# A change to a kernel

A Trainium2 kernel in raw Bass. Each change is traced through the code before it is run; then its result is given, and at the end why.

## The inputs

From the reference program:

~~~python
D_MODEL = 1024
BATCH = 1
SEQ = 1024
DEPTH = 2
CHUNK = 64
Q_BLOCK = 128
F32 = jnp.float32
HEAD_DIM = 64
N_HEADS_SB = 8
N_HEADS_FOX = 8
FORGET_BIAS = 3.0
N_HEADS_DSA = 16
DSA_LATENT = 192
DSA_ROPE = 64
DSA_KEY_DIM = DSA_ROPE + DSA_LATENT
DSA_V_HEAD = 64
IDX_HEADS = 16
IDX_DIM = 64
IDX_TOPK = 256
IDX_SCALE = (IDX_HEADS * IDX_DIM) ** -0.5
ROPE_THETA = 500000.0
D_FF = 2816
CONV_WIDTH = 3
LN_EPS = 1e-5
ALPHA = (2 * DEPTH) ** 0.25
BETA = (8 * DEPTH) ** -0.25
W_IN_AB = 3 * (N_HEADS_SB + N_HEADS_FOX) * HEAD_DIM + N_HEADS_FOX
W_IN_C = N_HEADS_DSA * DSA_KEY_DIM + DSA_ROPE + DSA_LATENT + IDX_HEADS * IDX_DIM + IDX_DIM + IDX_HEADS
kernel_name = 'hybrid_stickbreak_fox_dsa_convffn'
_drawn_inputs = setup_inputs
def setup_inputs(seed: int = 0) -> dict:
    key = jax.random.key(seed)
    ks = jax.random.split(key, 32)
    nrm = lambda k, shape, scale: jax.random.normal(k, shape, F32) * scale
    offsets = jax.random.randint(ks[1], (BATCH, 1), 0, 4096, dtype=jnp.int32)
    positions = (offsets + jnp.arange(SEQ, dtype=jnp.int32)[None, :]).astype(jnp.int32)
    inp = {'x': nrm(ks[0], (BATCH, SEQ, D_MODEL), 1.0), 'positions': positions}
    d_in = D_MODEL ** -0.5
    inp['l0_w_in'] = nrm(ks[2], (D_MODEL, W_IN_AB), d_in)
    inp['l0_b_f'] = FORGET_BIAS + nrm(ks[3], (N_HEADS_FOX,), 0.1)
    inp['l0_w_o'] = nrm(ks[4], (D_MODEL, D_MODEL), d_in * BETA)
    inp['l0_ln1_g'] = 1.0 + nrm(ks[5], (D_MODEL,), 0.02)
    inp['l0_ln1_b'] = nrm(ks[6], (D_MODEL,), 0.02)
    inp['l0_w_up'] = nrm(ks[7], (D_MODEL, 2 * D_FF), d_in)
    inp['l0_conv_w'] = nrm(ks[8], (CONV_WIDTH, D_FF), CONV_WIDTH ** -0.5)
    inp['l0_conv_b'] = nrm(ks[9], (D_FF,), 0.02)
    inp['l0_w_down'] = nrm(ks[10], (D_FF, D_MODEL), D_FF ** -0.5 * BETA)
    inp['l0_ln2_g'] = 1.0 + nrm(ks[11], (D_MODEL,), 0.02)
    inp['l0_ln2_b'] = nrm(ks[12], (D_MODEL,), 0.02)
    inp['l1_w_in'] = nrm(ks[13], (D_MODEL, W_IN_C), d_in)
    inp['l1_w_uv'] = nrm(ks[14], (N_HEADS_DSA, DSA_LATENT, DSA_V_HEAD), DSA_LATENT ** -0.5)
    inp['l1_w_o'] = nrm(ks[15], (N_HEADS_DSA * DSA_V_HEAD, D_MODEL), (N_HEADS_DSA * DSA_V_HEAD) ** -0.5 * BETA)
    inp['l1_ln1_g'] = 1.0 + nrm(ks[16], (D_MODEL,), 0.02)
    inp['l1_ln1_b'] = nrm(ks[17], (D_MODEL,), 0.02)
    inp['l1_w_up'] = nrm(ks[18], (D_MODEL, 2 * D_FF), d_in)
    inp['l1_conv_w'] = nrm(ks[19], (CONV_WIDTH, D_FF), CONV_WIDTH ** -0.5)
    inp['l1_conv_b'] = nrm(ks[20], (D_FF,), 0.02)
    inp['l1_w_down'] = nrm(ks[21], (D_FF, D_MODEL), D_FF ** -0.5 * BETA)
    inp['l1_ln2_g'] = 1.0 + nrm(ks[22], (D_MODEL,), 0.02)
    inp['l1_ln2_b'] = nrm(ks[23], (D_MODEL,), 0.02)
    return inp
def setup_inputs(seed=0):
    import zlib
    import numpy as np
    out = dict(_drawn_inputs(seed))
    spreads = {}
    factors = {'l0_b_f': 64.0,
     'l0_conv_b': 8.0,
     'l0_ln2_g': 2.688,
     'l1_ln1_g': 2.785,
     'l1_ln1_b': 2.782,
     'l1_conv_b': 8.0,
     'l1_ln2_g': 7.971,
     'l1_ln2_b': 8.211}
    for name, (base, spread) in spreads.items():
        noise = np.random.default_rng([zlib.crc32(name.encode()), seed]).standard_normal(out[name].shape)
        drawn = base * np.exp(spread * noise) if base else spread * noise
        out[name] = __import__('jax').numpy.asarray(drawn.astype(out[name].dtype))
    for name, factor in factors.items():
        out[name] = (out[name] * factor).astype(out[name].dtype)
    return out
~~~

## The kernel

This version passes the check below. Parts that the changes do not touch are left out, as marked.

~~~python
import numpy as np
from contextlib import ExitStack
import concourse.bass as bass
from concourse import mybir
F32 = mybir.dt.float32
BF16 = mybir.dt.bfloat16
I32 = mybir.dt.int32
ALU = mybir.AluOpType
ACT = mybir.ActivationFunctionType
AX = mybir.AxisListType
P = 128
D_MODEL = 1024
SEQ = 1024
DEPTH = 2
KT = D_MODEL // P
TB = SEQ // P
HALF = SEQ // 2
CHUNK = 64
HEAD_DIM = 64
N_SB = 8
N_FOX = 8
N_PAIRS = (N_SB + N_FOX) // 2
N_DSA = 16
LATENT = 192
ROPE = 64
# ... lines 26 to 29 left out
IDX_SCALE = float(IDX_HEADS * IDX_DIM) ** -0.5
SB_SCALE = float(HEAD_DIM) ** -0.5
DSA_SCALE = float(KEY_DIM) ** -0.5
THETA = 500000.0
D_FF = 2816
FT = D_FF // P
ALPHA = float((2 * DEPTH) ** 0.25)
LN_EPS = 1e-5
MASKED = -1e30
# ... lines 39 to 45 stand in the diff
def query_block(t):
    return TB - 1 - t % TB
# ... lines 48 to 50 left out
def since(first, n):
    return first + max(n, 0)
def before(pair, step, back):
    return (pair, step - back) if step >= back else (pair - 1, step - back + STEPS)
def trailing(pair, slot, kind, prev, lag, after_turn=None):
# ... lines 56 to 62 left out
def wait_if(eng, semaphore, value):
    if not isinstance(value, int) or value > 0:
        eng.wait_ge(semaphore, value)
def wait_apart(eng, always, *waits):
    values = [(s, v if isinstance(v, int) else eng.to_reg(v)) for s, v in waits]
    eng.wait_ge(*always)
    for s, v in values:
        wait_if(eng, s, v)
class Feed:
    def __init__(self, uses, used, dram, pieces, iters, counted=True):
        self.dram, self.pieces, self.iters = dram, pieces, iters
        self.base, self.used_base = dict(uses), dict(used)
        self.order, self.per_iter = [], {s: 0 for s in range(SLOTS)}
        for slot, _ in pieces:
            self.order.append(self.per_iter[slot])
            self.per_iter[slot] += 1
        for s in range(SLOTS):
            uses[s] += iters * self.per_iter[s]
            if counted:
                used[s] += iters * self.per_iter[s]
    def slot(self, n):
        return self.pieces[n][0]
    def use(self, n, i):
        slot = self.slot(n)
        return self.base[slot] + i * self.per_iter[slot] + self.order[n]
    def used(self, n, i):
        slot = self.slot(n)
        return self.used_base[slot] + i * self.per_iter[slot] + self.order[n]
def program(nc, t_in, out):
    with ExitStack() as ctx:
        start = (nc.sbuf_base + 63) // 64 * 64
        KB = 1024
# ... lines 95 to 107 left out
        def sem(name):
            layer_sems.append(nc.alloc_semaphore(name))
            return layer_sems[-1]
# ... lines 111 to 115 left out
        ident = keep("ident", [P, P], F32)
# ... lines 117 to 119 left out
        ln_mv = keep("ln_mv", [P, TB, 2], F32)
        ln_rstd = keep("ln_rstd", [P, TB], F32)
        ln_shift = keep("ln_shift", [P, TB], F32)
# ... lines 123 to 131 left out
        w_hi = [wroom(f"w_hi{s}", [P, KT * P], BF16) for s in range(SLOTS)]
        w_lo = [wroom(f"w_lo{s}", [P, KT * P], BF16) for s in range(SLOTS)]
        xt_hi = wroom("xt_hi", [P, KT, SEQ], BF16)
        xt_lo = wroom("xt_lo", [P, KT, SEQ], BF16)
        res_at = wroom.at
        x_res = wroom("x_res", [P, TB, D_MODEL], F32)
        arena = wroom.at
        ps = ctx.enter_context(nc.psum_tensor("ps", [P, 8, 512], F32))
        def banks(b):
            return ps[:, b:b + 2, :].rearrange("p a n -> p (a n)")
        w_loaded = [sem(f"w_loaded{s}") for s in range(SLOTS)]
        w_cast = [sem(f"w_cast{s}") for s in range(SLOTS)]
        w_split = [sem(f"w_split{s}") for s in range(SLOTS)]
        w_used = [sem(f"w_used{s}") for s in range(SLOTS)]
        layer_sems.clear()
        uses = {s: 0 for s in range(SLOTS)}
        used = {s: 0 for s in range(SLOTS)}
        feed_qkv = Feed(uses, used, lambda n, i: t_in["l0_qkv"][3 * i + n], [(0, 1024), (1, 1024), (2, 1024)],
                        N_PAIRS, counted=False)
# ... lines 151 to 174 stand in the diff
            sp.dma_start(w_stage[slot][:, 0:cols], feed.dram(n, i)).then_inc(w_loaded[slot], 16)
        def load_first(sp, feed):
            for n in range(len(feed.pieces)):
                if feed.order[n] == 0:
                    load_piece(sp, feed, n, 0)
        def load_rest(sp, feed):
            for n in range(len(feed.pieces)):
                if feed.order[n] > 0:
                    load_piece(sp, feed, n, 0)
            if feed.iters > 1:
                with sp.Fori(1, feed.iters) as i:
                    for n in range(len(feed.pieces)):
                        load_piece(sp, feed, n, i)
# ... lines 188 to 196 left out
        def split_first(pool, feed, ns=range(SLOTS)):
            for n in range(len(feed.pieces)):
                if feed.order[n] == 0 and feed.slot(n) in ns:
                    split_piece(pool, feed, n, 0)
# ... lines 201 to 208 left out
        def products(pe, feed, n, i, bank, act_hi, act_lo, k0, k1, first, last):
            slot = feed.slot(n)
            pe.wait_ge(w_split[slot], feed.use(n, i) + 1)
            for k in range(k0, k1):
                wh = w_hi[slot][:, (k - k0) * P:(k - k0 + 1) * P]
                wl = w_lo[slot][:, (k - k0) * P:(k - k0 + 1) * P]
                for m, (w, a) in enumerate(((wh, act_hi), (wh, act_lo), (wl, act_hi))):
                    for h in range(2):
                        mm = pe.matmul(ps[:, bank + h, :], w, a[:, k, h * HALF:(h + 1) * HALF],
# ... lines 218 to 238 stand in the diff
                wh, wl = w_hi[slot][:, k * P:(k + 1) * P], w_lo[slot][:, k * P:(k + 1) * P]
                for m, (w, a) in enumerate(((wh, xt_hi), (wh, xt_lo), (wl, xt_hi))):
                    mm = pe.matmul(ps[:, bank + h, :], w, a[:, k, h * HALF:(h + 1) * HALF],
                                   start=(k == 0 and m == 0), stop=(k == KT - 1 and m == 2))
            return mm
# ... lines 244 to 267 left out
        room = Room(arena)
# ... lines 269 to 392 left out
        room = Room(arena)
        mix_hi = room("mix_hi", [P, KT, SEQ], BF16)
        mix_lo = room("mix_lo", [P, KT, SEQ], BF16)
# ... lines 396 to 409 left out
        s_sfree = sem("score_bank_read")
# ... lines 411 to 415 left out
        s_pv, s_oh, s_ol = sem("pv_ready"), sem("mix_hi_written"), sem("mix_lo_written")
# ... lines 417 to 503 left out
            def turn(self, pe, pair, t, weights, ready, in_parts):
                pe.wait_ge(weights, ready)
                for n, j0, m in batch_list(t):
                    wait_if(pe, self.lo, BATCHES * pair + n - 1)
                    for j in range(m):
                        dst, cols = ps[:, 5 + n % 2, j * P:(j + 1) * P], slice((j0 + j) * P, (j0 + j + 1) * P)
                        if in_parts:
                            for a, part in enumerate(self.parts[t % 4]):
                                mm = pe.matmul(dst, part[:, cols], ident_b[:, :], start=(a == 0), stop=(a == 1))
                        else:
                            mm = pe.transpose(dst, self.prob[t % 4][:, cols], ident[:, :])
                    mm.then_inc(self.made, 1)
# ... lines 516 to 534 left out
        parts0 = [[sb(f"prob_{n}{b}", [P, SEQ], BF16, z_at[b] + 2 * KB * a) for a, n in enumerate(("hi", "lo"))]
                  for b in range(4)]
# ... lines 537 to 544 left out
        def pair_tensor(pe, pair, kind, prev, project):
            for slot in slots_of(kind, prev, 5):
# ... lines 547 to 573 left out
                for part, cuts in enumerate((((0, 3), (0, 1)), ((3, TB), (1, TB // 2)))):
# ... lines 575 to 581 left out
                    if part == 0:
                        pe.wait_ge(turning.lo, BATCHES * p + batches_through(4 * group + 3))
                        wait_if(pe, s_ol, 4 * p + group)
                    for j in range(*cuts[g]):
                        qs = max(0, j - 4) * P if g == 0 else j * P
                        ends = j == (TB, TB // 2)[g] - 1
                        for m, (v, pt) in enumerate(((v_hi, pt_hi), (v_lo, pt_hi), (v_hi, pt_lo))):
                            mm = pe.matmul(ps[hh * 64:hh * 64 + 64, 7, qs:512], v[:, j, hh * 64:hh * 64 + 64],
                                           pt[g][:, j, qs:512], start=(j == 0 and m == 0),
                                           stop=(ends and m == 2), skip_group_check=True)
# ... lines 592 to 599 stand in the diff
                if kind_then == "sb":
                    turning.turn(pe, p, t, s_wsb, STEPS * p + t + 1, False)
                elif kind_then == "fox":
                    turning.turn(pe, p, t, s_wfox, STEPS * (p - N_SB // 2) + t + 1, True)
# ... lines 604 to 828 left out
        def heads_vector(dve):
# ... lines 830 to 841 left out
                make_current_v(dve, hh, 0)
# ... lines 843 to 1024 stand in the diff
            conv = [room(f"conv{a}_{tag}", [P, SEQ], F32) for a in range(2)]
            conv_w = sb(f"conv_w_{tag}", [P, FT * 4], F32, 2560)
            assert keep.at <= 2560
            s_cw, s_zero = sem(f"{tag}_conv_w"), sem(f"{tag}_gate_pad")
            s_gt, s_cv, s_ge, s_hm, s_hh, s_hl = [sem(f"{tag}_{n}") for n in
                ("gate_copied", "conv_step", "gelu", "hidden", "hidden_hi", "hidden_lo")]
            def sync_program(sp):
                sp.dma_start(conv_w[:, :], conv_rows).then_inc(s_cw, 16)
                load_rest(sp, feed)
                load_first(sp, next_feed)
            def gpsimd_program(pool):
                for a in range(2):
                    pool.memset(gate[a][:, 0:2], 0.0).then_inc(s_zero, 1)
# ... lines 1038 to 1045 stand in the diff
                        products(pe, feed, 2 * a, i, 4 * a, xt_hi, xt_lo, 0, KT, True, True)
                        pe.wait_ge(s_hm, 2 * i - 1 + a)
                        products(pe, feed, 2 * a + 1, i, 4 * a + 2, xt_hi, xt_lo, 0, KT, True, True)
            def scalar_program(act):
                with act.Fori(0, feed.iters) as i:
                    for a in range(2):
                        act.wait_ge(w_used[2 * a], feed.used(2 * a, i) + 1)
                        act.wait_ge(s_cv, 3 * (2 * i))
                        act.activation(gate[a][:, 2:SEQ + 2], banks(4 * a), ACT.Copy).then_inc(s_gt, 1)
# ... lines 1055 to 1058 left out
            def vector_program(dve):
                dve.wait_ge(s_cw, 16)
                dve.wait_ge(s_zero, 2)
                with dve.Fori(0, feed.iters) as i:
                    for a in range(2):
# ... lines 1064 to 1068 left out
                        dve.tensor_scalar(conv[a][:, :], gate[a][:, 0:SEQ], tap(0), tap(3), ALU.mult,
                                          ALU.add).then_inc(s_cv, 1)
                        dve.wait_ge(s_cv, 3 * m + 1)
                        dve.scalar_tensor_tensor(conv[a][:, :], gate[a][:, 1:SEQ + 1], tap(1), conv[a][:, :],
                                                 ALU.mult, ALU.add).then_inc(s_cv, 1)
                        dve.wait_ge(s_cv, 3 * m + 2)
                        dve.scalar_tensor_tensor(conv[a][:, :], gate[a][:, 2:SEQ + 2], tap(2), conv[a][:, :],
                                                 ALU.mult, ALU.add).then_inc(s_cv, 1)
                        dve.wait_ge(s_ge, m + 1)
                        dve.wait_ge(w_used[2 * a + 1], feed.used(2 * a + 1, i) + 1)
                        dve.tensor_tensor(conv[a][:, :], conv[a][:, :], banks(4 * a + 2), ALU.mult).then_inc(s_hm, 1)
                        dve.wait_ge(s_hh, m + 1)
# ... lines 1081 to 1096 stand in the diff
        picky = [i for i in range(TB) if (i + 1) * P > TOPK]
        sc_at = {i: at_of[i] - at_of[picky[0]] for i in picky}
        room = Room(arena)
# ... lines 1100 to 1136 left out
        def index_sync(sp):
            for t, tab in ((0, rope_i), (2, rope_q)):
                for c in range(2):
                    rows = P if t == 0 else ROPE
                    sp.dma_start(tab[c][0:rows, :], tables[t + c][0:rows, :]).then_inc(s_tl5, 16)
# ... lines 1142 to 1145 left out
        def index_gpsimd(pool):
            split_rest(pool, feed_small)
# ... lines 1148 to 1169 stand in the diff
                    pe.wait_ge(s_f5, 4 * i + r)
                    if r == 2:
# ... lines 1172 to 1294 left out
        room = Room(after_score)
# ... lines 1296 to 1409 left out
        room = Room(arena + 8 * KB + 2 * TB * LATENT * 2 + (sum(span) * 2 + 31) // 32 * 32)
# ... lines 1411 to 1420 left out
        t_qk, t_mx, t_nm, t_ex, t_ri, t_w = [sem(n) for n in
            ("lat_scores", "lat_masked_max", "lat_neg_max", "lat_exp", "lat_inverse", "lat_weights")]
# ... lines 1423 to 1458 left out
        s_up, s_uph, s_upl = sem("up_projected"), sem("up_hi_written"), sem("up_lo_written")
# ... lines 1460 to 1465 left out
        def latent_tensor(pe, pair, kind, prev):
            for slot in slots_of(kind, prev, 7):
# ... lines 1468 to 1483 left out
                for part, cuts in enumerate((((0, 2), (0, 1)), ((2, 4), (1, 2)), ((4, TB), (2, TB // 2)))):
# ... lines 1485 to 1495 left out
                    for ct, parts in enumerate((((val_hi, low_cols, 0), (val_hi, low_cols, 1),
# ... lines 1497 to 1499 left out
                        if part == 0 and ct == 1:
                            wait_if(pe, s_upl, 4 * p + group)
                        for j in range(*cuts[g]):
                            qs = max(0, j - 4) * P if g == 0 else j * P
                            ends = j == (TB, TB // 2)[g] - 1
                            for m, (v, cols, hi_or_lo) in enumerate(parts):
                                mm = pe.matmul(dst[0:cols.stop - cols.start, qs:512], v[:, j, cols],
                                               pt7[g][:, hi_or_lo, j, qs:512], start=(j == 0 and m == 0),
                                               stop=(ends and m == len(parts) - 1), skip_group_check=True)
# ... lines 1509 to 1516 stand in the diff
                found = group_in(slot, 5, pair, kind, prev)
# ... lines 1518 to 1639 left out
        def attend_tensor(pe):
            pe.wait_ge(s_cp, 4 * feed_q.iters)
# ... lines 1642 to 1644 left out
        def attend_vector(dve):
            dve.wait_ge(s_ql, 4 * feed_q.iters)
            dve.wait_ge(s_hide, 2 * TB - len(picky))
            all_latent_pairs(dve, latent_vector)
        up1, up1_sems = feed_forward_up("up1", feed_up1, t_in["l1_conv"], feed_down1)
        run_phases(
# ... lines 1651 to 1661 stand in the diff
def rotary_order():
    return np.array(list(range(0, 8)) + list(range(16, 40)) + list(range(8, 16)) + list(range(40, 64)))
def rope_row_constants():
    rows = np.zeros((P, 4), np.float32)
# ... lines 1666 to 1675 left out
def kernel(**inputs):
# ... lines 1677 to 1687 left out
    s = tiles(w[:, :3072])
# ... lines 1689 to 1695 stand in the diff
    c3 = c2 + IDX_HEADS * IDX_DIM
# ... lines 1697 to 1704 left out
    d["l1_v128"] = tiles(lat[:, :P])[0]
    d["l1_v64w"] = tiles(np.concatenate([lat[:, P:], w[:, c4:]], 1), 80)[0]
    uv = np.zeros((2, P, N_DSA, 64), np.float32)
# ... lines 1708 to 1720 stand in the diff
    nc = bacc.Bacc("TRN2", target_bir_lowering=False, num_devices=1)
    arrays, t_in = {}, {}
    for name, v in d.items():
        arrays[f"in_{name}"] = v
        t_in[name] = nc.dram_tensor(f"in_{name}", v.shape, mybir.dt.from_np(v.dtype), kind="ExternalInput").ap()
# ... lines 1726 to 1729 left out
~~~

## The check

Each version is built for the chip and then run in the instruction-level simulator with its race detector on. The run must end, and the outputs must be finite and agree with the reference within bounds. A version can fail by a data race, a semaphore race, a deadlock, NaN or inf, wrong values, a read of memory that it has not written, or a refusal by the build. The simulator fills memory that was never written with NaN and refuses most reads of bytes that still belong to an earlier tile.

## Change 1, to the kernel above

~~~diff
--- before.py
+++ after.py
@@ -39,7 +39,10 @@
 HIDDEN_SCORE = -1e38
 TAKEN_SCORE = -3e38
 SLOTS = 4
-DOWN_CUT = [(0, 6), (6, 12), (12, 17), (17, 22)]
+LATE_BLOCKS = list(range(TB // 2, TB))
+EARLY_BLOCKS = list(range(TB // 2))
+BLOCKS = LATE_BLOCKS + EARLY_BLOCKS
+GROUP = TB // 2
 STEPS = 16
 TURN_LAG = {"sb": 3, "fox": 4, "latent": 4}
 assert SEQ % P == 0 and D_FF % P == 0 and N_DSA == 2 * N_PAIRS
@@ -151,24 +154,21 @@
         def strips(name, per_body, iters):
             return Feed(uses, used, lambda n, i: t_in[name][per_body * i + n],
                         [(n, KT * P) for n in range(per_body)], iters)
-        def down(name):
-            def dram(n, i):
-                a, b = DOWN_CUT[n % 4]
-                return t_in[name][2 * i + n // 4][:, a * P:b * P]
-            return Feed(uses, used, dram,
-                        [(n % 4, (DOWN_CUT[n % 4][1] - DOWN_CUT[n % 4][0]) * P) for n in range(8)], KT // 2)
-        feed_o0 = strips("l0_o", 4, 2)
+        def row_tiles(name, tiles):
+            return Feed(uses, used, lambda n, i: t_in[name][n % tiles],
+                        [(n % SLOTS, D_MODEL) for n in range(2 * tiles)], 1)
+        feed_o0 = row_tiles("l0_o", KT)
         feed_up0 = strips("l0_up", 4, FT // 2)
-        feed_down0 = down("l0_down")
+        feed_down0 = row_tiles("l0_down", FT)
         small_cols = [1024, 1024, 1024, 1024, KT * 80]
         small_names = ["l1_kidx", "l1_klat0", "l1_klat1", "l1_v128", "l1_v64w"]
         feed_small = Feed(uses, used, lambda n, i: t_in[small_names[n]],
                           [(s, c) for s, c in zip([0, 1, 2, 3, 0], small_cols)], 1)
         feed_qidx = strips("l1_qidx", 4, 2)
         feed_q = strips("l1_q", 4, 8)
-        feed_o1 = strips("l1_o", 4, 2)
+        feed_o1 = row_tiles("l1_o", KT)
         feed_up1 = strips("l1_up", 4, FT // 2)
-        feed_down1 = down("l1_down")
+        feed_down1 = row_tiles("l1_down", FT)
         def load_piece(sp, feed, n, i):
             slot, cols = feed.pieces[n]
             sp.wait_ge(w_split[slot], feed.use(n, i))
@@ -218,21 +218,24 @@
                                        start=(first and k == k0 and m == 0),
                                        stop=(last and k == k1 - 1 and m == 2))
             mm.then_inc(w_used[slot], 1)
-        def product_tile(pe, feed, act_hi, act_lo, k):
-            slot = feed.slot(0)
-            wh, wl = w_hi[slot][:, k * P:(k + 1) * P], w_lo[slot][:, k * P:(k + 1) * P]
-            for m, (w, a) in enumerate(((wh, act_hi), (wh, act_lo), (wl, act_hi))):
+        def row_product(pe, feed, n, bank, act_hi, act_lo, b, k, tiles):
+            slot = feed.slot(n)
+            rows = slice(b * P, (b + 1) * P)
+            for m, (a, w) in enumerate(((act_hi, w_hi), (act_hi, w_lo), (act_lo, w_hi))):
                 for h in range(2):
-                    mm = pe.matmul(ps[:, h, :], w, a[:, k, h * HALF:(h + 1) * HALF],
-                                   start=(k == 0 and m == 0), stop=(k == KT - 1 and m == 2))
+                    mm = pe.matmul(ps[:, bank + h, :], a[:, k, rows], w[slot][:, h * HALF:(h + 1) * HALF],
+                                   start=(k == 0 and m == 0), stop=(k == tiles - 1 and m == 2))
             return mm
-        def start_product(pe, slot, feed, act_hi, act_lo, tiles_ready, banks_read):
-            if 1 <= slot < KT:
-                if slot == 1:
-                    pe.wait_ge(w_split[feed.slot(0)], feed.use(0, 0) + 1)
+        def opening_product(pe, slot, first_slot, feed, act_hi, act_lo, tiles_ready, banks_read):
+            unit = slot - first_slot
+            if 0 <= unit < 2 * SLOTS:
+                n, j = unit // 2, unit % 2
+                if unit == 0:
                     pe.wait_ge(*tiles_ready)
                     pe.wait_ge(*banks_read)
-                product_tile(pe, feed, act_hi, act_lo, slot - 1)
+                if j == 0:
+                    pe.wait_ge(w_split[feed.slot(n)], feed.use(n, 0) + 1)
+                row_product(pe, feed, n, 2 * j, act_hi, act_lo, LATE_BLOCKS[j], n, KT)
         def product_part(pe, feed, n, h, ks):
             slot, bank = feed.slot(n), 2 * n
             for k in ks:
@@ -592,8 +595,8 @@
                     if part == 1:
                         mm.then_inc(s_pv, 1)
                 if not kind:
-                    start_product(pe, slot, feed_o0, mix_hi, mix_lo, (s_ol, 4 * (N_PAIRS - 1)),
-                                  (s_sfree, STEPS * N_PAIRS))
+                    opening_product(pe, slot, 1, feed_o0, mix_hi, mix_lo, (s_ol, 4 * (N_PAIRS - 1)),
+                                    (s_sfree, STEPS * N_PAIRS))
                 kind_then, p, t = trailing(pair, slot, kind, prev, None, 0)
                 if prev is None and kind_then and t == 0:
                     pe.wait_ge(s_pjl, 6)
@@ -843,182 +846,230 @@
             all_pairs(dve, pair_vector)
         opening = phase(start_sync, start_gpsimd, start_tensor, start_scalar, start_vector)
         heads = phase(heads_sync, heads_gpsimd, heads_tensor, heads_scalar, heads_vector)
-        def back_and_norm(tag, feed, act_hi, act_lo, cuts, names, free_at, next_feed, load_x=None, final=None,
-                          after=None, meanwhile=None, started=None):
-            pps = len(cuts)
-            body = len(feed.pieces) // pps
+        def back_and_norm(tag, feed, tiles, act_hi, act_lo, names, free_at, bank_of, next_feed, early, load_x=None,
+                          final=None, after=None, started=None):
             room = Room(free_at)
-            yt = [room(f"yt{b}_{tag}", [P, SEQ], F32) for b in range(2)]
-            ln_stats = room(f"ln_stats_{tag}", [P, TB, KT * 6], F32)
+            ln_stats = room(f"ln_stats_{tag}", [P, TB, 2 * 6], F32)
             g_rows = room(f"g_rows_{tag}", [P, D_MODEL], F32)
             b_rows = room(f"b_rows_{tag}", [P, D_MODEL], F32)
             s_gb, s_x = sem(f"{tag}_gb_loaded"), sem(f"{tag}_x_loaded")
-            s_yt, s_yT, s_acc = sem(f"{tag}_yt_written"), sem(f"{tag}_yt_transposed"), sem(f"{tag}_accumulated")
-            s_st, s_mv, s_sd, s_rs = [sem(f"{tag}_{n}") for n in ("stats", "moments", "deviation", "rstd")]
-            s_n, s_g, s_b = sem(f"{tag}_normed"), sem(f"{tag}_scaled"), sem(f"{tag}_shifted")
-            s_bv = sem(f"{tag}_shifted_by_vector") if final is not None else None
+            s_blk, s_acc = sem(f"{tag}_block_done"), sem(f"{tag}_accumulated")
+            s_st, s_mv, s_ve, s_sd, s_rs = [sem(f"{tag}_{n}") for n in
+                ("stats", "moments", "variance", "deviation", "rstd")]
+            s_g, s_b = sem(f"{tag}_scaled"), sem(f"{tag}_shifted")
             s_nt, s_nh, s_nl = sem(f"{tag}_norm_transposed"), sem(f"{tag}_norm_hi"), sem(f"{tag}_norm_lo")
             s_out = sem(f"{tag}_stored")
-            def col_slice(strip):
-                return bass.ds(strip * P, P)
+            tail = tiles - SLOTS
+            def block_done(eng, g, j):
+                n = g * tiles + tiles - 1
+                if j < GROUP - 1:
+                    eng.wait_ge(s_blk, (GROUP - 1) * g + j + 1)
+                else:
+                    eng.wait_ge(w_used[feed.slot(n)], feed.used(n, 0) + 1)
+            def turn_banks(i):
+                if i < GROUP:
+                    return bank_of[i % 2], bank_of[i % 2] + 1
+                return (bank_of[0], bank_of[1]) if i % 2 == 0 else (bank_of[2], bank_of[3])
+            def turned_views(i):
+                lo_bank, hi_bank = turn_banks(i)
+                cols = slice(BLOCKS[i] * P, (BLOCKS[i] + 1) * P)
+                for h, bank in enumerate((lo_bank, hi_bank)):
+                    ks = slice(4 * h, 4 * h + 4)
+                    yield xt_hi[:, ks, cols], xt_lo[:, ks, cols], ps[:, bank, :].rearrange("p (k n) -> p k n", k=4)
             def sync_program(sp):
                 if started:
                     sp.wait_ge(*started)
-                if load_x is not None:
-                    sp.dma_start(x_res[:, :, :], load_x).then_inc(s_x, 16)
-                load_rest(sp, feed)
+                for n in range(SLOTS, 2 * SLOTS):
+                    load_piece(sp, feed, n, 0)
+                    if load_x is not None:
+                        b = BLOCKS[n - SLOTS]
+                        sp.dma_start(x_res[:, b, :], load_x[:, b, :]).then_inc(s_x, 16)
                 if after:
                     sp.wait_ge(after["hidden_lo"], FT)
                 sp.dma_start(g_rows[:, :], names[0]).then_inc(s_gb, 16)
                 sp.dma_start(b_rows[:, :], names[1]).then_inc(s_gb, 16)
+                for n in range(2 * SLOTS, 2 * tiles):
+                    load_piece(sp, feed, n, 0)
+                    if load_x is not None and n < 3 * SLOTS:
+                        b = BLOCKS[n - SLOTS]
+                        sp.dma_start(x_res[:, b, :], load_x[:, b, :]).then_inc(s_x, 16)
                 if next_feed is not None:
                     load_first(sp, next_feed)
                 if final is not None:
-                    for b in range(TB):
-                        sp.wait_ge(s_bv if b % 2 else s_b, b // 2 + 1)
+                    for i, b in enumerate(BLOCKS):
+                        sp.wait_ge(s_b, i + 1)
                         sp.dma_start(final[b], x_res[:, b, :]).then_inc(s_out, 16)
                     sp.wait_ge(s_out, 16 * TB)
             def gpsimd_program(pool):
                 split_rest(pool, feed)
                 if next_feed is not None:
-                    split_first(pool, next_feed, (0, 1))
-                pool.wait_ge(s_gb, 32)
-                for b in range(0, TB, 1 if final is None else 2):
-                    pool.wait_ge(s_g, b + 1)
-                    pool.tensor_tensor(x_res[:, b, :], x_res[:, b, :], b_rows[:, :], ALU.add).then_inc(s_b, 1)
-                if next_feed is not None:
-                    split_first(pool, next_feed, (2, 3))
+                    split_first(pool, next_feed)
             def tensor_program(pe):
-                def turn(i, r):
-                    strip = body * i + r
-                    pe.wait_ge(s_yt, strip + 1)
-                    wait_if(pe, s_acc, 2 * (strip - 1))
-                    for b in range(TB):
-                        mm = pe.transpose(ps[:, 4 + 2 * (r % 2) + b // 4, b % 4 * P:(b % 4 + 1) * P],
-                                          yt[r % 2][:, b * P:(b + 1) * P], ident[:, :])
-                    mm.then_inc(s_yT, 1)
-                def strip_pair(i, first):
-                    for r in range(body):
-                        if not first or r >= 2:
-                            pe.wait_ge(s_yt, since(body * i, r - 1))
-                        for c, (a, b) in enumerate(cuts):
-                            if after and first and r == 0:
-                                pe.wait_ge(after["hidden_lo"], b)
-                                if c == 0:
-                                    pe.wait_ge(after["gate_copied"], FT - 1)
-                            if started and first and r == 0:
-                                pe.wait_ge(*started)
-                                product_tile(pe, feed, act_hi, act_lo, KT - 1).then_inc(w_used[feed.slot(0)], 1)
+                def tile(g, n, js):
+                    piece = g * tiles + n
+                    if js[0] == 0:
+                        pe.wait_ge(w_split[feed.slot(piece)], feed.use(piece, 0) + 1)
+                    for j in js:
+                        if after and g == 0 and n == 0:
+                            if j < 2:
+                                pe.wait_ge(after["gate_copied"], FT - 1 + j)
                             else:
-                                products(pe, feed, r * pps + c, i, 2 * (r % 2), act_hi, act_lo, a, b,
-                                         c == 0, c == pps - 1)
-                        if r:
-                            turn(i, r - 1)
-                    turn(i, body - 1)
-                strip_pair(0, True)
-                with pe.Fori(1, feed.iters) as i:
-                    strip_pair(i, False)
-                if final is None:
-                    for b in range(TB):
-                        pe.wait_ge(s_b, b + 1)
-                        pe.wait_ge(s_nl, max(2 * (b - 1), 0))
-                        for k in range(KT):
-                            mm = pe.transpose(ps[:, 4 + 2 * (b % 2) + k // 4, k % 4 * P:(k % 4 + 1) * P],
-                                              x_res[:, b, k * P:(k + 1) * P], ident[:, :])
-                        mm.then_inc(s_nt, 1)
-                        if meanwhile:
-                            meanwhile(pe, b, s_nl)
-                    if not meanwhile:
-                        pe.wait_ge(s_nl, 2 * TB)
+                                pe.wait_ge(after["up_read"], FT - 3 + j)
+                        if after and g == 0 and j == 0:
+                            pe.wait_ge(after["hidden_lo"], n + 1)
+                        if g == 1 and n == 0:
+                            pe.wait_ge(s_acc, j + 1)
+                        mm = row_product(pe, feed, piece, bank_of[j], act_hi, act_lo, BLOCKS[GROUP * g + j], n, tiles)
+                        if j == GROUP - 1:
+                            mm.then_inc(w_used[feed.slot(piece)], 1)
+                        elif n == tiles - 1:
+                            mm.then_inc(s_blk, 1)
+                def turn(i):
+                    pe.wait_ge(s_b, i + 1)
+                    if i == 0:
+                        pe.wait_ge(s_acc, GROUP + 1)
+                    elif i == 2:
+                        pe.wait_ge(s_acc, GROUP + 2)
+                    elif i == GROUP + 1:
+                        pe.wait_ge(s_acc, 2 * GROUP)
+                    freed = {1: 1, 2: 0, 3: 2, 4: 4, 5: 0, 6: 5, 7: 6}.get(i, 0)
+                    if freed:
+                        pe.wait_ge(s_nl, 2 * freed)
+                    for k in range(KT):
+                        mm = pe.transpose(ps[:, turn_banks(i)[k // 4], k % 4 * P:(k % 4 + 1) * P],
+                                          x_res[:, BLOCKS[i], k * P:(k + 1) * P], ident[:, :])
+                    mm.then_inc(s_nt, 1)
+                if started:
+                    pe.wait_ge(*started)
+                else:
+                    for n in range(SLOTS):
+                        tile(0, n, (0, 1))
+                for n in range(SLOTS):
+                    tile(0, n, (2, 3))
+                for n in range(SLOTS, tiles):
+                    tile(0, n, range(GROUP))
+                for n in range(tail):
+                    tile(1, n, range(GROUP))
+                for j in range(GROUP):
+                    for n in range(tail, tiles):
+                        tile(1, n, (j,))
+                        if early and n == tail + 1 and j in (1, 2):
+                            turn(2 * (j - 1))
+                    if early and j in (1, 2):
+                        turn(2 * j - 1)
+                if not early:
+                    return
+                def unit(n, h, ks):
+                    early(pe, n, h, ks)
+                for n in range(4):
+                    if n == 0:
+                        pe.wait_ge(s_nl, 2 * GROUP)
+                    pe.wait_ge(s_acc, GROUP + 1 + bank_of.index(2 * n))
+                    unit(n, 1, range(0, 4))
+                    if n == 3:
+                        turn(GROUP + 2)
+                    unit(n, 1, range(4, KT))
+                    if n in (1, 2):
+                        turn(GROUP + n - 1)
+                turn(GROUP + 3)
+                pe.wait_ge(s_nl, 2 * TB)
+                for n in range(4):
+                    unit(n, 0, range(KT))
             def scalar_program(act):
-                with act.Fori(0, feed.iters) as i:
-                    for r in range(body):
-                        n = r * pps + pps - 1
-                        act.wait_ge(w_used[feed.slot(n)], feed.used(n, i) + 1)
-                        act.wait_ge(s_yT, since(body * i, r - 1))
-                        act.activation(yt[r % 2][:, :], banks(2 * (r % 2)), ACT.Copy).then_inc(s_yt, 1)
-                act.wait_ge(s_mv, TB + 1)
-                act.activation(ln_rstd[:, :], ln_rstd[:, :], ACT.Sqrt).then_inc(s_sd, 1)
-                act.wait_ge(s_rs, 2)
-                def norm(b):
-                    act.activation(x_res[:, b, :], x_res[:, b, :], ACT.Identity, scale=ln_rstd[:, b:b + 1],
-                                   bias=ln_shift[:, b:b + 1]).then_inc(s_n, 1)
-                ahead = 3 if final is None else TB
-                for b in range(ahead):
-                    norm(b)
-                if final is None:
-                    for b in range(TB):
-                        act.wait_ge(s_nt, b + 1)
-                        if b + ahead < TB:
-                            norm(b + ahead)
-                        for h in range(2):
-                            act.activation(xt_hi[:, 4 * h:4 * h + 4, b * P:(b + 1) * P],
-                                           ps[:, 4 + 2 * (b % 2) + h, :].rearrange("p (k n) -> p k n", k=4),
-                                           ACT.Copy).then_inc(s_nh, 1)
+                def deviation(i):
+                    cell = ln_rstd[:, BLOCKS[i]:BLOCKS[i] + 1]
+                    act.wait_ge(s_ve, i + 1)
+                    act.activation(cell, cell, ACT.Sqrt).then_inc(s_sd, 1)
+                def highs(i):
+                    act.wait_ge(s_nt, i + 1)
+                    for hi, _, src in turned_views(i):
+                        act.activation(hi, src, ACT.Copy).then_inc(s_nh, 1)
+                for i in range(GROUP):
+                    deviation(i)
+                if not early:
+                    for i in range(GROUP, TB):
+                        deviation(i)
+                    return
+                deviation(GROUP)
+                highs(0)
+                deviation(GROUP + 1)
+                highs(1)
+                highs(2)
+                deviation(GROUP + 2)
+                highs(3)
+                deviation(GROUP + 3)
+                for i in range(GROUP, TB):
+                    highs(i)
             def vector_program(dve):
-                if load_x is not None:
-                    dve.wait_ge(s_x, 16)
-                with dve.Fori(0, feed.iters) as i:
-                    for r in range(body):
-                        dve.wait_ge(s_yT, body * i + r + 1)
-                        for h in range(2):
-                            cell = x_res[:, 4 * h:4 * h + 4, col_slice(body * i + r)]
-                            dve.scalar_tensor_tensor(
-                                cell, cell, ALPHA,
-                                ps[:, 4 + 2 * (r % 2) + h, :].rearrange("p (b n) -> p b n", b=4),
-                                ALU.mult, ALU.add).then_inc(s_acc, 1)
-                        wait_apart(dve, (s_acc, 2), (s_acc, 2 * (body * i + r + 1)))
-                        for b in range(TB):
-                            dve.bn_stats(ln_stats[:, b, bass.ds(6 * (body * i + r), 6)],
-                                         x_res[:, b, col_slice(body * i + r)]).then_inc(s_st, 1)
-                dve.wait_ge(s_st, TB * KT)
-                for b in range(TB):
+                def accumulate(i):
+                    g, j, b = i // GROUP, i % GROUP, BLOCKS[i]
+                    block_done(dve, g, j)
+                    if load_x is not None:
+                        dve.wait_ge(s_x, 16 * (i + 1))
+                    dve.scalar_tensor_tensor(x_res[:, b, :], x_res[:, b, :], ALPHA, banks(bank_of[j]), ALU.mult,
+                                             ALU.add).then_inc(s_acc, 1)
+                    dve.wait_ge(s_acc, i + 1)
+                    for h in range(2):
+                        dve.bn_stats(ln_stats[:, b, 6 * h:6 * h + 6],
+                                     x_res[:, b, h * HALF:(h + 1) * HALF]).then_inc(s_st, 1)
+                    dve.wait_ge(s_st, 2 * i + 2)
                     dve.bn_aggr(ln_mv[:, b, :], ln_stats[:, b, :]).then_inc(s_mv, 1)
-                dve.wait_ge(s_mv, TB)
-                dve.tensor_scalar(ln_rstd[:, :], ln_mv[:, :, 1], LN_EPS, None, ALU.add).then_inc(s_mv, 1)
-                dve.wait_ge(s_sd, 1)
-                dve.reciprocal(ln_rstd[:, :], ln_rstd[:, :]).then_inc(s_rs, 1)
-                dve.wait_ge(s_rs, 1)
-                dve.scalar_tensor_tensor(ln_shift[:, :], ln_mv[:, :, 0], -1.0, ln_rstd[:, :], ALU.mult,
-                                         ALU.mult).then_inc(s_rs, 1)
-                dve.wait_ge(s_gb, 32)
-                def lows(b):
-                    for h in range(2):
-                        dve.wait_ge(s_nh, 2 * b + h + 1)
-                        dve.tensor_tensor(xt_lo[:, 4 * h:4 * h + 4, b * P:(b + 1) * P],
-                                          ps[:, 4 + 2 * (b % 2) + h, :].rearrange("p (k n) -> p k n", k=4),
-                                          xt_hi[:, 4 * h:4 * h + 4, b * P:(b + 1) * P],
-                                          ALU.subtract).then_inc(s_nl, 1)
-                for b in range(TB):
-                    dve.wait_ge(s_n, b + 1)
-                    dve.tensor_tensor(x_res[:, b, :], x_res[:, b, :], g_rows[:, :], ALU.mult).then_inc(s_g, 1)
-                    if final is not None and b % 2:
-                        dve.wait_ge(s_g, b + 1)
-                        dve.tensor_tensor(x_res[:, b, :], x_res[:, b, :], b_rows[:, :], ALU.add).then_inc(s_bv, 1)
-                    if final is None and b >= 2:
-                        lows(b - 2)
-                if final is None:
-                    lows(TB - 2)
-                    lows(TB - 1)
+                    dve.wait_ge(s_mv, i + 1)
+                    dve.tensor_scalar(ln_rstd[:, b:b + 1], ln_mv[:, b, 1:2], LN_EPS, None, ALU.add).then_inc(s_ve, 1)
+                def normalize(i):
+                    b = BLOCKS[i]
+                    if i == 0:
+                        dve.wait_ge(s_gb, 32)
+                    dve.scalar_tensor_tensor(x_res[:, b, :], x_res[:, b, :], ln_mv[:, b, 0:1], g_rows[:, :],
+                                             ALU.subtract, ALU.mult).then_inc(s_g, 1)
+                    dve.wait_ge(s_sd, i + 1)
+                    dve.reciprocal(ln_rstd[:, b:b + 1], ln_rstd[:, b:b + 1]).then_inc(s_rs, 1)
+                    dve.wait_ge(s_g, i + 1)
+                    dve.wait_ge(s_rs, i + 1)
+                    dve.scalar_tensor_tensor(x_res[:, b, :], x_res[:, b, :], ln_rstd[:, b:b + 1], b_rows[:, :],
+                                             ALU.mult, ALU.add).then_inc(s_b, 1)
+                def lows(i):
+                    for h, (hi, lo, src) in enumerate(turned_views(i)):
+                        dve.wait_ge(s_nh, 2 * i + h + 1)
+                        dve.tensor_tensor(lo, src, hi, ALU.subtract).then_inc(s_nl, 1)
+                for i in range(GROUP):
+                    accumulate(i)
+                for i in range(GROUP):
+                    normalize(i)
+                if not early:
+                    for i in range(GROUP, TB):
+                        accumulate(i)
+                        normalize(i)
+                    return
+                accumulate(GROUP)
+                lows(0)
+                accumulate(GROUP + 1)
+                lows(1)
+                lows(2)
+                accumulate(GROUP + 2)
+                lows(3)
+                normalize(GROUP)
+                accumulate(GROUP + 3)
+                normalize(GROUP + 1)
+                lows(GROUP)
+                normalize(GROUP + 2)
+                lows(GROUP + 1)
+                normalize(GROUP + 3)
+                lows(GROUP + 2)
+                lows(GROUP + 3)
             return phase(sync_program, gpsimd_program, tensor_program, scalar_program, vector_program)
         hroom = Room(arena)
         hid_hi = hroom("hid_hi", [P, FT, SEQ], BF16)
         hid_lo = hroom("hid_lo", [P, FT, SEQ], BF16)
         after_hid = hroom.at
         def early_strips(feed):
-            parts = {4: (0, range(0, 4)), 5: (0, range(4, 8)), 6: (1, range(0, 4)), 7: (1, range(4, 8))}
-            def meanwhile(pe, b, norm_lo):
-                if b in parts:
-                    n, ks = parts[b]
-                    if ks[0] == 0:
-                        pe.wait_ge(w_split[feed.slot(n)], feed.use(n, 0) + 1)
-                    pe.wait_ge(norm_lo, TB)
-                    product_part(pe, feed, n, 0, ks)
-                if b == TB - 1:
-                    pe.wait_ge(norm_lo, 2 * TB)
-                    for n in range(2):
-                        product_part(pe, feed, n, 1, range(KT)).then_inc(w_used[feed.slot(n)], 1)
-            return meanwhile
+            def unit(pe, n, h, ks):
+                if h == 1 and ks[0] == 0:
+                    pe.wait_ge(w_split[feed.slot(n)], feed.use(n, 0) + 1)
+                mm = product_part(pe, feed, n, h, ks)
+                if h == 0 and ks[-1] == KT - 1:
+                    mm.then_inc(w_used[feed.slot(n)], 1)
+            return unit
         def feed_forward_up(tag, feed, conv_rows, next_feed):
             room = Room(after_hid)
             gate = [room(f"gate{a}_{tag}", [P, SEQ + 2], F32) for a in range(2)]
@@ -1038,8 +1089,6 @@
                 split_rest(pool, feed)
                 split_first(pool, next_feed)
             def tensor_program(pe):
-                products(pe, feed, 2, 0, 4, xt_hi, xt_lo, 0, KT, True, True)
-                products(pe, feed, 3, 0, 6, xt_hi, xt_lo, 0, KT, True, True)
                 with pe.Fori(1, feed.iters) as i:
                     for a in range(2):
                         pe.wait_ge(s_gt, 2 * i - 1 + a)
@@ -1081,16 +1130,36 @@
                         dve.tensor_tensor(hid_lo[:, m, :], conv[a][:, :], hid_hi[:, m, :],
                                           ALU.subtract).then_inc(s_hl, 1)
             programs = phase(sync_program, gpsimd_program, tensor_program, scalar_program, vector_program)
-            return programs, dict(hidden_lo=s_hl, gate_copied=s_gt)
+            return programs, dict(hidden_lo=s_hl, gate_copied=s_gt, up_read=s_hm)
+        def v_blocks(pe, feed, n, cols, bank, blocks):
+            slot = feed.slot(n)
+            for b in blocks:
+                for k in range(KT):
+                    for m, (a, w) in enumerate(((xt_hi, w_hi), (xt_lo, w_hi), (xt_hi, w_lo))):
+                        mm = pe.matmul(ps[:, bank + b // 4, b % 4 * cols:(b % 4 + 1) * cols],
+                                       a[:, k, b * P:(b + 1) * P], w[slot][:, k * cols:(k + 1) * cols],
+                                       start=(k == 0 and m == 0), stop=(k == KT - 1 and m == 2))
+            return mm
+        def early_small(feed):
+            def unit(pe, n, h, ks):
+                if h == 1 and ks[0] == 0:
+                    pe.wait_ge(w_split[feed.slot(n)], feed.use(n, 0) + 1)
+                if n < 3:
+                    mm = product_part(pe, feed, n, h, ks)
+                else:
+                    mm = v_blocks(pe, feed, n, P, 6, [4 * h + k // 2 for k in ks if k % 2 == 0])
+                if h == 0 and ks[-1] == KT - 1:
+                    mm.then_inc(w_used[feed.slot(n)], 1)
+            return unit
         up0, up0_sems = feed_forward_up("up0", feed_up0, t_in["l0_conv"], feed_down0)
         run_phases(
             opening, heads,
-            back_and_norm("o0", feed_o0, mix_hi, mix_lo, [(0, KT)], (t_in["l0_ln1_g"], t_in["l0_ln1_b"]),
-                          arena + 32 * KB, feed_up0, load_x=t_in["x"], meanwhile=early_strips(feed_up0),
+            back_and_norm("o0", feed_o0, KT, mix_hi, mix_lo, (t_in["l0_ln1_g"], t_in["l0_ln1_b"]),
+                          arena + 32 * KB, (0, 2, 4, 6), feed_up0, early_strips(feed_up0), load_x=t_in["x"],
                           started=(s_ol, 4 * N_PAIRS)),
             up0,
-            back_and_norm("dn0", feed_down0, hid_hi, hid_lo, DOWN_CUT, (t_in["l0_ln2_g"], t_in["l0_ln2_b"]),
-                          after_hid, feed_small, after=up0_sems))
+            back_and_norm("dn0", feed_down0, FT, hid_hi, hid_lo, (t_in["l0_ln2_g"], t_in["l0_ln2_b"]),
+                          after_hid, (0, 4, 2, 6), feed_small, early_small(feed_small), after=up0_sems))
         clear_sems()
         span = [(i + 1) * P for i in range(TB)]
         at_of = [sum(span[:i]) for i in range(TB)]
@@ -1148,22 +1217,10 @@
             split_first(pool, feed_qidx)
             split_rest(pool, feed_qidx)
             split_first(pool, feed_q)
-        def v_strip(pe, n, cols, bank):
-            slot = feed_small.slot(n)
-            pe.wait_ge(w_split[slot], feed_small.use(n, 0) + 1)
-            for b in range(TB):
-                for k in range(KT):
-                    for m, (a, w) in enumerate(((xt_hi, w_hi), (xt_lo, w_hi), (xt_hi, w_lo))):
-                        mm = pe.matmul(ps[:, bank + b // 4, b % 4 * cols:(b % 4 + 1) * cols],
-                                       a[:, k, b * P:(b + 1) * P], w[slot][:, k * cols:(k + 1) * cols],
-                                       start=(k == 0 and m == 0), stop=(k == KT - 1 and m == 2))
-            mm.then_inc(w_used[slot], 1)
         def index_tensor(pe):
-            for n in range(3):
-                products(pe, feed_small, n, 0, 2 * n, xt_hi, xt_lo, 0, KT, True, True)
-            v_strip(pe, 3, P, 6)
+            pe.wait_ge(w_split[feed_small.slot(4)], feed_small.use(4, 0) + 1)
             pe.wait_ge(s_f5, 1)
-            v_strip(pe, 4, 80, 0)
+            v_blocks(pe, feed_small, 4, 80, 0, range(TB)).then_inc(w_used[feed_small.slot(4)], 1)
             pe.wait_ge(s_f5, 3)
             with pe.Fori(0, feed_qidx.iters) as i:
                 for r in range(4):
@@ -1509,8 +1566,8 @@
                     if part == 2:
                         mm.then_inc(t_pv, 1)
                 if not kind:
-                    start_product(pe, slot, feed_o1, xt_hi, xt_lo, (s_upl, 4 * (N_PAIRS - 1)),
-                                  (t_mx, STEPS * N_PAIRS))
+                    opening_product(pe, slot, 2, feed_o1, xt_hi, xt_lo, (s_upl, 4 * (N_PAIRS - 1)),
+                                    (t_mx, STEPS * N_PAIRS))
                 turned, p, t = trailing(pair, slot, kind, prev, None, 0)
                 if turned:
                     turn_parts(pe, p, t)
@@ -1651,11 +1708,11 @@
             phase(index_sync, index_gpsimd, index_tensor, index_scalar, index_vector),
             phase(topk_sync, topk_gpsimd, topk_tensor, topk_scalar, topk_vector),
             phase(attend_sync, attend_gpsimd, attend_tensor, attend_scalar, attend_vector),
-            back_and_norm("o1", feed_o1, xt_hi, xt_lo, [(0, KT)], (t_in["l1_ln1_g"], t_in["l1_ln1_b"]),
-                          arena, feed_up1, meanwhile=early_strips(feed_up1), started=(s_upl, 4 * N_PAIRS)),
+            back_and_norm("o1", feed_o1, KT, xt_hi, xt_lo, (t_in["l1_ln1_g"], t_in["l1_ln1_b"]),
+                          arena, (0, 2, 4, 6), feed_up1, early_strips(feed_up1), started=(s_upl, 4 * N_PAIRS)),
             up1,
-            back_and_norm("dn1", feed_down1, hid_hi, hid_lo, DOWN_CUT, (t_in["l1_ln2_g"], t_in["l1_ln2_b"]),
-                          after_hid, None, final=out, after=up1_sems))
+            back_and_norm("dn1", feed_down1, FT, hid_hi, hid_lo, (t_in["l1_ln2_g"], t_in["l1_ln2_b"]),
+                          after_hid, (0, 4, 2, 6), None, None, final=out, after=up1_sems))
 def tiles(w, cols=P):
     k, n = w.shape
     return np.ascontiguousarray(w.reshape(k // P, P, n // cols, cols).transpose(2, 1, 0, 3).reshape(n // cols, P, -1))
@@ -1689,7 +1746,7 @@
     d["l0_qkv"] = c(s.reshape(2, 3, 4, P, -1).transpose(0, 2, 1, 3, 4).reshape(24, P, -1))
     d["l0_wf"] = c(w[:, 3072:].reshape(KT, P, 8).transpose(1, 0, 2))
     d["l0_bf"] = c(a["l0_b_f"].reshape(8, 1))
-    d["l0_o"] = tiles(a["l0_w_o"])
+    d["l0_o"] = c(a["l0_w_o"].reshape(KT, P, D_MODEL))
     w = a["l1_w_in"]
     c0 = N_DSA * KEY_DIM
     c2 = c0 + ROPE + LATENT
@@ -1708,13 +1765,13 @@
     wuv = a["l1_w_uv"].transpose(1, 0, 2)
     uv[0], uv[1, :64], uv[1, 64:] = wuv[:P], wuv[P:], wuv[P:]
     d["l1_uv"] = c(uv.transpose(1, 0, 2, 3))
-    d["l1_o"] = tiles(a["l1_w_o"])
+    d["l1_o"] = c(a["l1_w_o"].reshape(KT, P, D_MODEL))
     for n in range(2):
         up = tiles(a[f"l{n}_w_up"])
         d[f"l{n}_up"] = c(up.reshape(2, FT, P, -1).transpose(1, 0, 2, 3).reshape(2 * FT, P, -1))
         conv = np.concatenate([a[f"l{n}_conv_w"], a[f"l{n}_conv_b"][None]])
         d[f"l{n}_conv"] = c(conv.reshape(4, FT, P).transpose(2, 1, 0).reshape(P, -1))
-        d[f"l{n}_down"] = tiles(a[f"l{n}_w_down"])
+        d[f"l{n}_down"] = c(a[f"l{n}_w_down"].reshape(FT, P, D_MODEL))
         for m in (1, 2):
             for q in "gb":
                 d[f"l{n}_ln{m}_{q}"] = c(np.broadcast_to(a[f"l{n}_ln{m}_{q}"], (P, D_MODEL)))
~~~

### Trace

1. The diff in order.
   - Constants: `DOWN_CUT` goes; `LATE_BLOCKS` = 4..7, `EARLY_BLOCKS` = 0..3, `BLOCKS` = 4,5,6,7,0,1,2,3, `GROUP` = 4.
   - Feeds: `row_tiles` gives 2*tiles pieces in slots n%4, 1024 columns each, for o0, down0, o1 and down1.
   - `row_product` uses activations as stationary operand and weights as moving operand. `opening_product` replaces `start_product` and uses banks 0..3.
   - Call sites: heads opens at slot 1, latent at slot 2.
   - `back_and_norm` is rewritten: `s_blk`, `s_ve`, per-block `s_x`, `turn_banks`, and new programs on all engines.
   - `early_strips` and `early_small` become unit functions. Two leading products leave the up phase and three leave the index phase. `v_blocks` replaces `v_strip`.
   - The dictionary gains `up_read`. The host layouts of `l*_o` and `l*_down` become row tiles.

2. Layout and shapes. `a["l0_w_o"].reshape(KT, P, D_MODEL)` puts input feature k*128+p on partition p of tile k, matching `mix_hi[:, k, ...]`. Stationary is [128,128], moving is [128,512] bf16, and each output is 512 fp32, exactly one bank. `x_res[:, b, :]` is rows by features, so the product lands the right way round without a transpose. `w_hi` slots are KT*P = 1024 wide, which fits D_MODEL.

3. Feed counts. For tiles = 8 there are 16 pieces, 4 per slot. For tiles = 22 there are 44, 11 per slot. Group 1 holds its last four pieces (40..43 for FT) in slots 0..3 while `for j in range(GROUP)` revisits them; `w_used` rises only at j = 3. No load beyond these pieces can overwrite a slot before that, since the next split of a slot depends on its use count. `split_piece` is left out, so its exact wait is not visible.

4. Opening units. Units 0..7 give n = unit//2 and j = unit%2, covering tiles 0..3 for blocks 4 and 5 in banks 0..3. That matches `bank_of[0]` = 0 and `bank_of[1]` = 2 for o0 and o1. Afterwards `tile(0, n, (2, 3))` fills banks 4..7 behind `started`. Does the tail have slots up to 8 and 9? `slots_of` is left out and nothing printed decides it. The tiles read are k ≤ 3, inside what `4 * (N_PAIRS - 1)` covers if each pair writes one tile.

5. Does `block_done` count correctly? In group 0, j = 0,1,2 raise `s_blk` to 1,2,3 at the last tile; in group 1 to 4,5,6. The waits are 3g+j+1: 1,2,3 then 4,5,6. For j = 3 in o0 and o1 the wait is on `w_used` of piece 7 or 15, slot 3, raised by that block's own last matmul. The counts agree.

6. Group 1 reuse of banks. `pe.wait_ge(s_acc, j + 1)` at n = 0 precedes the write of `bank_of[j]`; `accumulate(j)` read that bank. Closed for all four.

7. Vector chain. `accumulate` waits `s_acc` before `bn_stats`, `s_st` before `bn_aggr`, `s_mv` before the epsilon add. ScalarE waits `s_ve`, and the reciprocal waits `s_sd`. The second normalize waits both `s_g` and `s_rs`. Each same-engine read after write has a wait.

8. `s_x`. Eight DMAs each add 16 to one semaphore, with no completion wait between them; `load_piece` waits on `w_split`, not on the preceding x DMA. `dve.wait_ge(s_x, 16 * (i + 1))` then reads block i alone. The Trainium skill's page "DMA: Bandwidth & Descriptors" warns that two in-flight DMAs on one semaphore can fill an earlier threshold. On the chip this is a real hazard. Whether it trips here depends on whether the checker splits a DMA's increment or orders one queue's DMAs, so it stays a possible C.

9. Transposes on the PE, o0 (`bank_of` = 0,2,4,6). In the tail loop of group 1:
   - j = 0: tiles 4..7 of i = 4 into banks 0,1; `s_blk` = 4.
   - j = 1: tiles 4,5 of i = 5 into banks 2,3, then `turn(0)`, then tiles 6,7; `s_blk` = 5; then `turn(1)`.
   - j = 2: tiles into banks 4,5 with `turn(2)` inside, then `turn(3)`.

   `turn(0)` writes banks 0,1 after `s_acc` ≥ 5, so `accumulate(4)` has read them. Closed.

10. `turn(1)`: `turn_banks(1)` gives `bank_of[1 % 2], bank_of[1 % 2] + 1` = banks 2,3. These hold the finished sum of i = 5, which `accumulate(5)` must read. What does `turn(1)` wait for? `s_b` ≥ 2, and `freed[1]` = 1, so `s_nl` ≥ 2. The `s_acc` branches are i = 0 (5), i = 2 (6) and i = 5 (8); i = 1 has none. The largest `s_acc` value seen so far is 5.

11. Could `s_nl` ≥ 2 imply `accumulate(5)`? VectorE order is `accumulate(GROUP)`, `lows(0)`, `accumulate(GROUP + 1)`, `lows(1)`. `lows(0)` raises `s_nl` to 2 before `accumulate(5)` starts. `s_b` ≥ 2 comes from the normalize of group 0, earlier still. Nothing orders the read of banks 2,3 before the transposes overwrite them. The wait for `s_acc` 6 arrives only in `turn(2)`, which follows.

12. Timing of the same spot. The increment of `s_nl` to 2 releases the PE's transposes into banks 2,3, while VectorE goes on to `block_done` (`s_blk` ≥ 5, already met) and reads `banks(2)`. The PSUM page of the Trainium skill gives this TensorE write against a VectorE read of one bank and quadrant as a collision, with no arbitration. The sum of block 1 could also be lost. In dn0, `bank_of[1]` = 4 and the same gap appears on banks 4,5.

13. Remaining turns. `turn(2)` reuses banks 0,1 after `lows(0)`, which `turn(1)` waited for. `turn(3)` waits `s_nl` ≥ 4, `lows(1)` done. `turn(4)` waits 8, `turn(5)` has `s_acc` 8, `turn(6)` waits 10, `turn(7)` waits 12. All consistent, so only `turn(1)` is short.

14. Deadlock? `turn(0)` needs `accumulate(4)`, which needs `s_blk` = 4, already issued. `lows(0)` needs `highs(0)`, which needs `turn(0)` and `deviation(4)`; the latter needs only `accumulate(4)`. No cycle there. Early units write odd banks 2n+1 for h = 1, while turns 4..7 use even banks; `s_nl` ≥ 8 and the `s_acc` waits free them.

15. Weighing. The shared `s_x` is earlier in time but depends on how DMA increments are modelled. The missing order between `accumulate(5)` and `turn(1)` holds on every schedule and in three phases. The expected failure is a data race on PSUM banks 2,3 in the o0 norm phase, with a semaphore race on `s_x` as the main alternative.

Verdict before the run: it fails with a data race (chance of passing: 5 in 100).

### Result

The version failed with a semaphore race.

~~~text
SemaphoreRace: DVE (I-10039) waits for semaphore $172 o0_x_loaded >= 64, which can be met by SP (I-214) (incremented it to 64) and also by SP (I-228) (incremented it to 128): on hardware the wait may pass after either.
~~~

## Trying a fix

Step 8 found this: DVE's `o0_x_loaded >= 64` is `accumulate(3)`, SP's I-214 the fourth x DMA, I-228 the eighth. SP must wait for earlier x DMAs before each next, needing no new semaphore. Steps 10 to 12's `turn(1)` gap is mended at its wait for `s_acc`.

~~~diff
--- before.py
+++ after.py
@@ -883,4 +883,5 @@
                     load_piece(sp, feed, n, 0)
                     if load_x is not None:
+                        wait_if(sp, s_x, 16 * (n - SLOTS))
                         b = BLOCKS[n - SLOTS]
                         sp.dma_start(x_res[:, b, :], load_x[:, b, :]).then_inc(s_x, 16)
@@ -892,4 +893,5 @@
                     load_piece(sp, feed, n, 0)
                     if load_x is not None and n < 3 * SLOTS:
+                        wait_if(sp, s_x, 16 * (n - SLOTS))
                         b = BLOCKS[n - SLOTS]
                         sp.dma_start(x_res[:, b, :], load_x[:, b, :]).then_inc(s_x, 16)
@@ -929,5 +931,5 @@
                     if i == 0:
                         pe.wait_ge(s_acc, GROUP + 1)
-                    elif i == 2:
+                    elif i == 1:
                         pe.wait_ge(s_acc, GROUP + 2)
                     elif i == GROUP + 1:
~~~

Each x increment now follows all increments that an earlier `s_x` wait counts, so no later one can stand in. `turn(1)` waits for `s_acc` 6, and `turn(2)` follows it in PE order. No cycle arises: `accumulate(5)` needs only `s_blk` 5 and `lows(0)`, both supplied by work issued before `turn(1)`. No space or semaphore is added. What remains is a fault hidden behind the first, likely in the opening banks 2 and 3 or the left-out split waits. Chance of passing: 77 in 100.

The patched version passed the check.

The run confirms that the patched version passes, though it was not run on a chip. The patch cures the fault but gives up overlap: no two x DMAs are in flight together, and later `load_piece` calls queue behind those waits. "SP must wait" is too strong; a semaphore per block would also do. "needs only `s_blk` 5 and `lows(0)`" omits `s_x` ≥ 96 in o0. The `turn(1)` hunk was not tested alone.

## Why change 1 failed

A later increment is harmless to a wait for at least a count if it is ordered after that wait or after the increments counted. The DMA page agrees: a DMA's 16 arrives in parts, and DMAs sharing a semaphore can fill a threshold together. Before, one DMA loaded `x_res` and `dve.wait_ge(s_x, 16)` took its whole count. In change 1 eight DMAs add to `s_x`, and the eighth is ordered neither after the wait for 64 in `accumulate(3)` nor after the landing of the first four. On a chip, VectorE might read a block not fully landed.

The trace in hindsight. Step 8 found the fault, and step 15 ranked it wrongly. Step 8 left it "a possible C", dependent on "whether the checker splits a DMA's increment or orders one queue's DMAs". The DMA page it cites had settled that completion is not FIFO per issuing engine, and the check names semaphore races. Step 15 admitted that `s_x` comes earlier, then preferred the PSUM fault. In `vector_program` the four group-0 calls of `accumulate` precede every `turn`, so the missing order on `s_x` is met first.

The second fault, steps 10 to 12, stands on the printed code, but no run reported it. Step 12's "already met" for `s_blk` ≥ 5 is not assured: `lows(0)` needs `turn(0)`, and the matmul that raises `s_blk` to 5 comes after `turn(0)` in PE order. The gap does not depend on it. The change set it off: the old norm transposes waited for `s_b`, which came only after the statistics of all blocks, while the new turns run among the accumulations. In the patched version the wait for `s_acc` ≥ 6 stands at `turn(1)`, and `turn(2)`, later in the same PE program, needs none of its own.

To carry over. When one load becomes several DMAs on one semaphore, check every wait for a partial count: unless each later DMA is issued after that wait, or after the counted ones have landed, it can be a semaphore race even when one engine issues them in order.
